# Start-up loads and transposes, take positions, and the final block's drain in a hand-synchronised convolution and MLP layer

A Trainium2 kernel in raw Bass, reviewed for correctness before it was run.

## The reference

~~~python
import jax
import jax.numpy as jnp
from jax import lax
import numpy as np
D_MODEL = 2048
BATCH = 1
SEQ = 512
DEPTH = 1
N_MIXERS = 4
HEAD_DIM = 128
N_HEADS = D_MODEL // HEAD_DIM
D_FF = 4 * D_MODEL
EPS = 1e-6
NEG = -1e30
BIG = 1e4
CONV_WIDTH = 3
NSA_KV_GROUPS = 4
NSA_HPG = N_HEADS // NSA_KV_GROUPS
CMP_LEN = 32
CMP_STRIDE = 16
SEL_LEN = 64
SEL_TOPK = 16
WINDOW = 512
Q_BLOCK = 128
SEL_Q_CHUNK = 64
POOL_WINDOWS = (2, 4, 8, 16)
POOL_GROUP = D_MODEL // len(POOL_WINDOWS)
NSA_IN_WIDTH = N_HEADS * HEAD_DIM + 6 * NSA_KV_GROUPS * HEAD_DIM + 3 * N_HEADS
kernel_name = 'hybrid_interleaved_conv_nsa_pool_stickbreak'
def rmsnorm(x, g):
    xf = x.astype(jnp.float32)
    y = xf * lax.rsqrt(jnp.mean(xf * xf, axis=-1, keepdims=True) + EPS)
    return (y * g.astype(jnp.float32)).astype(x.dtype)
def short_conv_mixer(h, w_in, conv_w, w_out):
    d = h.shape[-1]
    b_gate, c_gate, v = jnp.split(h @ w_in, 3, axis=-1)
    u = c_gate * v
    y = lax.conv_general_dilated(
        u, conv_w[:, None, :].astype(u.dtype), window_strides=(1,),
        padding=[(CONV_WIDTH - 1, 0)], dimension_numbers=('NWC', 'WIO', 'NWC'),
        feature_group_count=d)
    return (b_gate * y) @ w_out
def _compress(t, pos, w1, w2):
    bsz, seq, g, dh = t.shape
    n_c = (seq - CMP_LEN) // CMP_STRIDE + 1
    r = CMP_LEN // CMP_STRIDE
    chunks = t.reshape(bsz, seq // CMP_STRIDE, CMP_STRIDE, g, dh)
    blocks = jnp.concatenate([chunks[:, j:j + n_c] for j in range(r)], axis=2)
    blocks = blocks + pos[:, None, :].astype(t.dtype)
    flat = jnp.moveaxis(blocks, 3, 2).reshape(bsz, n_c, g, CMP_LEN * dh)
    return jax.nn.silu(flat @ w1) @ w2
def nsa_mixer(h, w_in, q_gain, k_gain, cmp_pos, cmp_w1, cmp_w2, w_out):
    bsz, seq, _ = h.shape
    H, G, hpg, dh = N_HEADS, NSA_KV_GROUPS, NSA_HPG, HEAD_DIM
    dt = h.dtype
    scale = dh ** -0.5
    offs = [int(o) for o in np.cumsum([H * dh] + [G * dh] * 6)]
    q, kc, vc, ks, vs, kw, vw, gates = jnp.split(h @ w_in, offs, axis=-1)
    q = rmsnorm(q.reshape(bsz, seq, G, hpg, dh), q_gain)
    pos_q = jnp.arange(seq)
    kcc = rmsnorm(_compress(kc.reshape(bsz, seq, G, dh), cmp_pos[0], cmp_w1[0], cmp_w2[0]), k_gain[0])
    vcc = _compress(vc.reshape(bsz, seq, G, dh), cmp_pos[1], cmp_w1[1], cmp_w2[1])
    n_c = kcc.shape[1]
    c_end = jnp.arange(n_c) * CMP_STRIDE + CMP_LEN - 1
    c_valid = (c_end[None, :] <= pos_q[:, None])[None, :, None, None, :]
    s_c = jnp.einsum('bqghd,bcgd->bqghc', q, kcc).astype(jnp.float32) * scale
    p_c = jnp.where(c_valid, jax.nn.softmax(jnp.where(c_valid, s_c, NEG), axis=-1), 0.0)
    o_cmp = jnp.einsum('bqghc,bcgd->bqghd', p_c.astype(dt), vcc)
    n_s = seq // SEL_LEN
    ci = np.arange(n_c)[:, None]
    sj = np.arange(n_s)[None, :]
    overlap = ((ci * CMP_STRIDE < (sj + 1) * SEL_LEN) &
               (ci * CMP_STRIDE + CMP_LEN > sj * SEL_LEN)).astype(np.float32)
    imp = jnp.einsum('bqgc,cs->bqgs', p_c.sum(axis=3), jnp.asarray(overlap))
    blk = jnp.arange(n_s)[None, :]
    cur = (pos_q // SEL_LEN)[:, None]
    forced = ((blk == 0) | (blk == cur) | (blk == cur - 1))[:, None, :]
    blk_valid = (blk * SEL_LEN <= pos_q[:, None])[:, None, :]
    imp = jnp.where(forced, BIG, jnp.where(blk_valid, imp, -BIG))
    k_top = min(SEL_TOPK, n_s)
    _, idx = lax.top_k(imp, k_top)
    ks_b = rmsnorm(ks.reshape(bsz, seq, G, dh), k_gain[1]).reshape(bsz, n_s, SEL_LEN, G, dh).transpose(0, 3, 1, 2, 4)
    vs_b = vs.reshape(bsz, n_s, SEL_LEN, G, dh).transpose(0, 3, 1, 2, 4)
    n_q = seq // SEL_Q_CHUNK
    q_ch = q.reshape(bsz, n_q, SEL_Q_CHUNK, G, hpg, dh).swapaxes(0, 1)
    idx_ch = idx.reshape(bsz, n_q, SEL_Q_CHUNK, G, k_top).swapaxes(0, 1)
    pos_ch = pos_q.reshape(n_q, SEL_Q_CHUNK)
    bi = jnp.arange(bsz)[:, None, None, None]
    gi = jnp.arange(G)[None, None, :, None]
    lane = jnp.arange(SEL_LEN)
    def sel_chunk(args):
        qc, ic, pc = args
        kg = ks_b[bi, gi, ic]
        vg = vs_b[bi, gi, ic]
        s = jnp.einsum('bcghd,bcgkld->bcghkl', qc, kg).astype(jnp.float32) * scale
        kpos = ic[..., None] * SEL_LEN + lane
        valid = (kpos <= pc[None, :, None, None, None])[:, :, :, None]
        s = jnp.where(valid, s, NEG)
        sh = s.shape
        p = jax.nn.softmax(s.reshape(sh[:4] + (sh[4] * sh[5],)), axis=-1).reshape(sh)
        return jnp.einsum('bcghkl,bcgkld->bcghd', p.astype(dt), vg)
    o_sel = lax.map(sel_chunk, (q_ch, idx_ch, pos_ch)).swapaxes(0, 1).reshape(bsz, seq, G, hpg, dh)
    nb = seq // Q_BLOCK
    nw = WINDOW // Q_BLOCK
    kwn = rmsnorm(kw.reshape(bsz, seq, G, dh), k_gain[2])
    kp = jnp.pad(kwn, ((0, 0), (WINDOW, 0), (0, 0), (0, 0))).reshape(bsz, nb + nw, Q_BLOCK, G, dh)
    vp = jnp.pad(vw.reshape(bsz, seq, G, dh), ((0, 0), (WINDOW, 0), (0, 0), (0, 0))).reshape(bsz, nb + nw, Q_BLOCK, G, dh)
    k_band = jnp.concatenate([kp[:, j:j + nb] for j in range(nw + 1)], axis=2)
    v_band = jnp.concatenate([vp[:, j:j + nb] for j in range(nw + 1)], axis=2)
    qpos = jnp.arange(nb)[:, None] * Q_BLOCK + jnp.arange(Q_BLOCK)[None, :]
    kpos = jnp.arange(nb)[:, None] * Q_BLOCK - WINDOW + jnp.arange((nw + 1) * Q_BLOCK)[None, :]
    w_valid = ((kpos[:, None, :] <= qpos[:, :, None]) & (qpos[:, :, None] - kpos[:, None, :] < WINDOW)
               & (kpos[:, None, :] >= 0))[None, :, :, None, None, :]
    qb = q.reshape(bsz, nb, Q_BLOCK, G, hpg, dh)
    s_w = jnp.einsum('bnqghd,bnkgd->bnqghk', qb, k_band).astype(jnp.float32) * scale
    p_w = jax.nn.softmax(jnp.where(w_valid, s_w, NEG), axis=-1)
    o_win = jnp.einsum('bnqghk,bnkgd->bnqghd', p_w.astype(dt), v_band).reshape(bsz, seq, G, hpg, dh)
    g = jax.nn.sigmoid(gates.astype(jnp.float32)).astype(dt).reshape(bsz, seq, G, hpg, 3)
    o = g[..., 0:1] * o_cmp + g[..., 1:2] * o_sel + g[..., 2:3] * o_win
    return o.reshape(bsz, seq, H * dh) @ w_out
def pool_mixer(h, w_grp, scale):
    bsz, seq, d = h.shape
    n_g = len(POOL_WINDOWS)
    hg = h.reshape(bsz, seq, n_g, POOL_GROUP).astype(jnp.float32)
    c0 = jnp.concatenate([jnp.zeros((bsz, 1, n_g, POOL_GROUP), jnp.float32), jnp.cumsum(hg, axis=1)], axis=1)
    win = jnp.array(POOL_WINDOWS)[None, :]
    pos = jnp.arange(seq)[:, None]
    lo = jnp.maximum(pos + 1 - win, 0)
    cnt = jnp.minimum(pos + 1, win).astype(jnp.float32)
    lower = c0[:, lo, jnp.arange(n_g)[None, :]]
    pooled = (c0[:, 1:] - lower) / cnt[None, :, :, None] - hg
    y = jnp.einsum('bsgc,gce->bsge', pooled.astype(h.dtype), w_grp).reshape(bsz, seq, d)
    return y * scale
def stick_breaking_mixer(h, w_in, q_gain, k_gain, w_out):
    bsz, seq, _ = h.shape
    H, dh = N_HEADS, HEAD_DIM
    q, k, v = jnp.split(h @ w_in, 3, axis=-1)
    q = rmsnorm(q.reshape(bsz, seq, H, dh), q_gain)
    k = rmsnorm(k.reshape(bsz, seq, H, dh), k_gain)
    v = v.reshape(bsz, seq, H, dh)
    nb = seq // Q_BLOCK
    qb = q.reshape(bsz, nb, Q_BLOCK, H, dh).swapaxes(0, 1)
    kpos = jnp.arange(seq)
    scale = dh ** -0.5
    def block(args):
        qc, i = args
        qpos = i * Q_BLOCK + jnp.arange(Q_BLOCK)
        z = jnp.einsum('bqhd,bkhd->bhqk', qc, k).astype(jnp.float32) * scale
        before = kpos[None, :] < qpos[:, None]
        log_1m = jnp.where(before, jax.nn.log_sigmoid(-z), 0.0)
        tail = lax.cumsum(log_1m, axis=3, reverse=True) - log_1m
        a = jnp.where(before, jnp.exp(jax.nn.log_sigmoid(z) + tail), 0.0)
        return jnp.einsum('bhqk,bkhd->bqhd', a.astype(v.dtype), v)
    o = lax.map(block, (qb, jnp.arange(nb))).swapaxes(0, 1).reshape(bsz, seq, H * dh)
    return o @ w_out
def squared_relu_mlp(h, w1, w2):
    a = jax.nn.relu(h @ w1)
    return (a * a) @ w2
def _n_layers_of(kind):
    return len(range(kind, DEPTH, N_MIXERS))
def setup_inputs(seed: int = 0) -> dict:
    key = jax.random.key(seed)
    ks = iter(jax.random.split(key, 32))
    f32 = jnp.float32
    D, dh, L = D_MODEL, HEAD_DIM, CMP_LEN
    nA, nB, nC, nD = (_n_layers_of(kd) for kd in range(N_MIXERS))
    def nrm(shape, fan_in, mult=1.0):
        return jax.random.normal(next(ks), shape, f32) * (mult * fan_in ** -0.5)
    def gain(shape):
        return 1.0 + 0.05 * jax.random.normal(next(ks), shape, f32)
    return {
        'x': jax.random.normal(next(ks), (BATCH, SEQ, D), f32),
        'mix_norm': gain((DEPTH, D)),
        'mlp_norm': gain((DEPTH, D)),
        'mlp_w1': nrm((DEPTH, D, D_FF), D),
        'mlp_w2': nrm((DEPTH, D_FF, D), D_FF),
        'conv_w_in': nrm((nA, D, 3 * D), D),
        'conv_w': nrm((nA, CONV_WIDTH, D), CONV_WIDTH),
        'conv_w_out': nrm((nA, D, D), D),
        'nsa_w_in': nrm((nB, D, NSA_IN_WIDTH), D),
        'nsa_q_gain': gain((nB, dh)),
        'nsa_k_gain': gain((nB, 3, dh)),
        'nsa_cmp_pos': 0.5 * jax.random.normal(next(ks), (nB, 2, L, dh), f32),
        'nsa_cmp_w1': nrm((nB, 2, L * dh, dh), L * dh),
        'nsa_cmp_w2': nrm((nB, 2, dh, dh), dh),
        'nsa_w_out': nrm((nB, N_HEADS * dh, D), N_HEADS * dh),
        'pool_w': nrm((nC, len(POOL_WINDOWS), POOL_GROUP, POOL_GROUP), POOL_GROUP),
        'pool_scale': gain((nC, D)),
        'sb_w_in': nrm((nD, D, 3 * N_HEADS * dh), D),
        'sb_q_gain': gain((nD, dh)),
        'sb_k_gain': gain((nD, dh)),
        'sb_w_out': nrm((nD, N_HEADS * dh, D), N_HEADS * dh),
    }
def reference(x, mix_norm, mlp_norm, mlp_w1, mlp_w2, conv_w_in, conv_w, conv_w_out,
              nsa_w_in, nsa_q_gain, nsa_k_gain, nsa_cmp_pos, nsa_cmp_w1, nsa_cmp_w2, nsa_w_out,
              pool_w, pool_scale, sb_w_in, sb_q_gain, sb_k_gain, sb_w_out):
    for i in range(DEPTH):
        kind, j = i % N_MIXERS, i // N_MIXERS
        h = rmsnorm(x, mix_norm[i])
        if kind == 0:
            y = short_conv_mixer(h, conv_w_in[j], conv_w[j], conv_w_out[j])
        elif kind == 1:
            y = nsa_mixer(h, nsa_w_in[j], nsa_q_gain[j], nsa_k_gain[j], nsa_cmp_pos[j],
                          nsa_cmp_w1[j], nsa_cmp_w2[j], nsa_w_out[j])
        elif kind == 2:
            y = pool_mixer(h, pool_w[j], pool_scale[j])
        else:
            y = stick_breaking_mixer(h, sb_w_in[j], sb_q_gain[j], sb_k_gain[j], sb_w_out[j])
        x = x + y
        x = x + squared_relu_mlp(rmsnorm(x, mlp_norm[i]), mlp_w1[i], mlp_w2[i])
    return x
_drawn_inputs = setup_inputs
def setup_inputs(seed=0):
    import zlib
    import numpy as np
    out = dict(_drawn_inputs(seed))
    spreads = {}
    factors = {}
    for name, (base, spread) in spreads.items():
        noise = np.random.default_rng([zlib.crc32(name.encode()), seed]).standard_normal(out[name].shape)
        drawn = base * np.exp(spread * noise) if base else spread * noise
        out[name] = jnp.asarray(drawn.astype(out[name].dtype))
    for name, factor in factors.items():
        out[name] = (out[name] * factor).astype(out[name].dtype)
    return out
~~~

## The kernel before

This version passed the check below.

~~~python
from contextlib import ExitStack
import concourse.bass as bass
from concourse import mybir
P = 128
F32 = mybir.dt.float32
F32R = mybir.dt.float32r
ALU = mybir.AluOpType
ACT = mybir.ActivationFunctionType
AX = mybir.AxisListType
EPS = 1e-6
KT = 16
BW = 512
NT = BW // P
RING = 4
GRAN = 4
TAKE_AT = (4, 6, 8, 10)
NRAW = 2
def conv_mlp_layer(nc, x, mix_norm, mlp_norm, w1, w2, conv_w_in, conv_w, conv_w_out, out):
    S, D = x.shape
    FF = w1.shape[1]
    CW = conv_w.shape[0]
    MT = S // P
    DT = D // P
    NQ = D // BW
    NC = FF // D
    assert S == BW and DT == KT and MT == NT and CW == 3 and NQ == 4
    IN0 = 0
    OUT0 = IN0 + 3 * NQ
    MLP0 = OUT0 + NQ
    NB = MLP0 + 2 * NQ * NC
    x_v = x.rearrange("(m p) d -> p m d", p=P)
    out_v = out.rearrange("(m p) d -> p m d", p=P)
    w_in_v = conv_w_in.rearrange("(k p) n -> p k n", p=P)
    w_out_v = conv_w_out.rearrange("(k p) n -> p k n", p=P)
    w1_v = w1.rearrange("(k p) n -> p k n", p=P)
    w2_v = w2.rearrange("(k p) n -> p k n", p=P)
    with ExitStack() as ctx:
        def sb(name, shape, dt):
            return ctx.enter_context(nc.sbuf_tensor(name, shape, dt))
        def sem(name):
            return ctx.enter_context(nc.semaphore(name))
        resid = sb("resid", [P, MT, D], F32)
        h_hi = sb("h_hi", [P, DT, S], F32R)
        h_lo = sb("h_lo", [P, DT, S], F32R)
        z_hi = sb("z_hi", [P, KT, S], F32R)
        z_lo = sb("z_lo", [P, KT, S], F32R)
        w_raw = sb("w_raw", [P, NRAW, GRAN, BW], F32)
        w_hi = sb("w_hi", [P, RING, BW], F32R)
        w_lo = sb("w_lo", [P, RING, BW], F32R)
        u_pad = sb("u_pad", [P, NT, CW - 1 + S], F32)
        tmp = sb("tmp", [P, 2, S], F32)
        rstd_b = sb("rstd_b", [P, S], F32)
        ident = sb("ident", [P, P], F32)
        cols = sb("cols", [P, (2 + CW) * DT], F32)
        sumsq = sb("sumsq", [P, MT, NQ], F32)
        stat = sb("stat", [P, 5, MT], F32)
        var, root, r0, r1, rstd = (stat[:, i, :] for i in range(5))
        ones = tmp[:, 0, 0:P]
        diag = tmp[:, 1, :].rearrange("p (m t) -> p m t", t=P)
        squares = tmp[:].rearrange("p a s -> p (a s)")
        rows = u_pad[:, 0, 0:P]
        NR = (2 + CW) * DT
        ps = [ctx.enter_context(nc.psum_tensor(f"ps{i}", [P, BW], F32)) for i in range(2 * NT)]
        x_in = [sem(f"x_in{m}") for m in range(MT)]
        rows_in = [sem(f"rows_in{i}") for i in range(3)]
        raw_in = [sem(f"raw_in{i}") for i in range(NRAW)]
        w_hi_ready = sem("w_hi_ready")
        w_lo_ready = sem("w_lo_ready")
        w_used = sem("w_used")
        bank_free = sem("bank_free")
        z_ready = sem("z_ready")
        turned = sem("turned")
        h_hi_ready = sem("h_hi_ready")
        h_lo_ready = sem("h_lo_ready")
        squared = sem("squared")
        var_ready = sem("var_ready")
        root_ready = sem("root_ready")
        diag_ready = sem("diag_ready")
        spread = sem("spread")
        rstd_ready = sem("rstd_ready")
        ident0 = sem("ident0")
        ident_ready = sem("ident_ready")
        cols_turned = sem("cols_turned")
        cols_ready = sem("cols_ready")
        summed = sem("summed")
        newton = sem("newton")
        conv_step = sem("conv_step")
        relu_step = sem("relu_step")
        u_ready = sem("u_ready")
        stored = sem("stored")
        mix_gain = cols[:, 0:DT]
        mlp_gain = cols[:, DT:2 * DT]
        def bank(b, i):
            return ps[NT * (b % 2) + i]
        block = ctx.enter_context(nc.Block())
        @block.sync
        def _(sp):
            for m in range(MT):
                sp.dma_start(resid[:, m, :], x_v[:, m, :]).then_inc(x_in[m], 16)
            def load_block(b, view, k0, c0, free=True):
                for g in range(KT // GRAN):
                    tile = view[:, bass.ds(k0 + GRAN * g, GRAN), bass.ds(c0, BW)]
                    if not isinstance(b, int):
                        tile = bass.AP(tile.tensor, sp.snap(tile.offset), tile.ap)
                    if free or g >= NRAW:
                        sp.wait_ge(w_lo_ready, KT * b + GRAN * (g + 1 - NRAW))
                    sp.dma_start(w_raw[:, g % NRAW, :, :], tile).then_inc(raw_in[g % NRAW], 16)
            for q in range(NQ):
                for j, part in enumerate((1, 2, 0)):
                    load_block(IN0 + 3 * q + j, w_in_v, 0, D * part + BW * q, free=q + j > 0)
            with sp.Fori(0, NQ) as n:
                load_block(OUT0 + n, w_out_v, 0, BW * n)
            with sp.Fori(0, NC) as c:
                with sp.Fori(0, NQ) as j:
                    load_block(MLP0 + 2 * NQ * c + j, w1_v, 0, D * c + BW * j)
                with sp.Fori(0, NQ) as n:
                    load_block(MLP0 + 2 * NQ * c + NQ + n, w2_v, KT * c, BW * n)
            for n in range(NQ):
                for m in range(MT):
                    sp.wait_ge(bank_free, NT * (NB - NQ + n) + m + 1)
                    sp.dma_start(out_v[:, m, BW * n:BW * (n + 1)],
                                 resid[:, m, BW * n:BW * (n + 1)]).then_inc(stored, 16)
            sp.wait_ge(stored, 16 * NQ * MT)
        @block.gpsimd
        def _(pool):
            pool.dma_start(rows[0:DT, :], mix_norm.rearrange("(k p) -> k p", p=P)).then_inc(rows_in[0], 16)
            pool.dma_start(rows[DT:2 * DT, :], mlp_norm.rearrange("(k p) -> k p", p=P)).then_inc(rows_in[1], 16)
            pool.dma_start(rows[2 * DT:NR, :], conv_w.rearrange("j (k p) -> (j k) p", p=P)).then_inc(rows_in[2], 16)
            nc.gpsimd.memset(ident[:], 0.0).then_inc(ident0, 1)
            pool.wait_ge(ident0, 1)
            nc.gpsimd.affine_select(out=ident[:], in_=ident[:], compare_op=ALU.not_equal, fill=1.0, base=0,
                                    pattern=[[-1, P]], channel_multiplier=1).then_inc(ident_ready, 1)
        @block.scalar
        def _(act):
            def split_hi(b, k, first=False):
                if k % GRAN == 0:
                    act.wait_ge(raw_in[k // GRAN % NRAW], 16 * (b * (KT // GRAN // NRAW) + k // (GRAN * NRAW) + 1))
                if not first or k >= RING:
                    act.wait_ge(w_used, KT * b + k + 1 - RING)
                nc.scalar.activation(w_hi[:, k % RING, :], w_raw[:, k // GRAN % NRAW, k % GRAN, :],
                                     ACT.Copy).then_inc(w_hi_ready, 1)
            squares_done = [0]
            def square(m, n, width):
                if squares_done[0]:
                    act.wait_ge(squared, squares_done[0])
                squares_done[0] += 1
                at = slice(width * n, width * (n + 1))
                nc.scalar.activation(squares[:, 0:width], resid[:, m, at], ACT.Square,
                                     accum_out=sumsq[:, m, n:n + 1]).then_inc(squared, 1)
            def h_part(kk, done, gain, bk):
                act.wait_ge(turned, done)
                nc.scalar.activation(h_hi[:, kk, :], ps[bk][:], ACT.Copy,
                                     scale=gain[:, kk:kk + 1]).then_inc(h_hi_ready, 1)
            for m in range(MT - 1):
                act.wait_ge(x_in[m], 16)
                square(m, 0, D // 2)
                square(m, 1, D // 2)
            act.wait_ge(cols_ready, 1)
            for k in range(KT):
                h_part(k, k + 1, mix_gain, NT + k % NT)
                split_hi(0, k, first=True)
                if k == 2:
                    act.wait_ge(x_in[MT - 1], 16)
                    square(MT - 1, 0, D // 2)
                    square(MT - 1, 1, D // 2)
                if k == 6:
                    act.wait_ge(var_ready, 1)
                    nc.scalar.activation(root, var, ACT.Sqrt).then_inc(root_ready, 1)
            with act.Fori(1, OUT0 + 1) as b:
                for k in range(KT):
                    split_hi(b, k)
            for n in range(NQ):
                b = OUT0 + 1 + n
                last = n == NQ - 1
                for k in range(KT):
                    split_hi(b, k)
                    m = k - (6 if last else 8)
                    if 0 <= m < MT:
                        act.wait_ge(bank_free, NT * (b - 1) + m + 1)
                        square(m, n, BW)
                    j = k - (8 if last else 11)
                    if 0 <= j < NT:
                        h_part(NT * n + j, DT + NT * n + j + 1, mlp_gain, NT * ((b - 1) % 2) + j)
                    if last and k == 13:
                        act.wait_ge(var_ready, 2)
                        nc.scalar.activation(root, var, ACT.Sqrt).then_inc(root_ready, 1)
            with act.Fori(MLP0 + 1, NB) as b:
                for k in range(KT):
                    split_hi(b, k)
        @block.vector
        def _(dve):
            def link(ins, on, value):
                ins.then_inc(on, 1)
                dve.wait_ge(on, value)
            def split_lo(b, k):
                dve.wait_ge(w_hi_ready, KT * b + k + 1)
                nc.vector.tensor_tensor(w_lo[:, k % RING, :], w_raw[:, k // GRAN % NRAW, k % GRAN, :],
                                        w_hi[:, k % RING, :].bitcast(F32), ALU.subtract).then_inc(w_lo_ready, 1)
            def h_part(kk, done, gain, bk):
                dve.wait_ge(h_hi_ready, done)
                nc.vector.scalar_tensor_tensor(out=h_lo[:, kk, :], in0=ps[bk][:], scalar=gain[:, kk:kk + 1],
                                               in1=h_hi[:, kk, :].bitcast(F32), op0=ALU.mult,
                                               op1=ALU.subtract).then_inc(h_lo_ready, 1)
            def mean_square(n, parts, done):
                dve.wait_ge(squared, done)
                link(nc.vector.tensor_reduce(rstd, sumsq[:, :, 0:parts], AX.X, ALU.add), summed, n)
                nc.vector.tensor_scalar(var, rstd, 1.0 / D, EPS, ALU.mult, ALU.add).then_inc(var_ready, 1)
                nc.vector.memset(ones, 1.0)
            def rstd_diagonals(n):
                dve.wait_ge(root_ready, n)
                link(nc.vector.reciprocal(r0, root), newton, 5 * n - 4)
                link(nc.vector.tensor_tensor(r1, r0, r0, ALU.mult), newton, 5 * n - 3)
                link(nc.vector.tensor_tensor(r1, r1, var, ALU.mult), newton, 5 * n - 2)
                link(nc.vector.tensor_scalar(r1, r1, -0.5, 1.5, ALU.mult, ALU.add), newton, 5 * n - 1)
                link(nc.vector.tensor_tensor(rstd, r0, r1, ALU.mult), newton, 5 * n)
                for m in range(MT):
                    ins = nc.vector.tensor_scalar(diag[:, m, :], ident[:], rstd[:, m:m + 1], None, ALU.mult)
                ins.then_inc(diag_ready, 1)
            def rstd_copy(n):
                dve.wait_ge(spread, n)
                nc.vector.tensor_copy(rstd_b[:], ps[NT][:]).then_inc(rstd_ready, 1)
            def take_c(b, i, bk, q):
                nc.vector.tensor_tensor(u_pad[:, i, CW - 1:], bk, rstd_b[:], ALU.mult).then_inc(bank_free, 1)
            def take_v(b, i, bk, q):
                link(nc.vector.tensor_tensor(tmp[:, 0, :], bk, rstd_b[:], ALU.mult), bank_free, NT * b + (i + 1))
                link(nc.vector.tensor_tensor(u_pad[:, i, CW - 1:], u_pad[:, i, CW - 1:], tmp[:, 0, :], ALU.mult),
                     u_ready, NT * q + (i + 1))
            def split_z(value, idx, on, count, ready):
                link(nc.vector.tensor_copy(z_hi[:, bass.ds(idx, 1), :], value), on, count)
                link(nc.vector.tensor_tensor(z_lo[:, bass.ds(idx, 1), :], value,
                                             z_hi[:, bass.ds(idx, 1), :].bitcast(F32), ALU.subtract), z_ready, ready)
            def take_b(b, i, bk, q):
                done = 5 * NT * q + 5 * i
                t, y = tmp[:, 0, :], tmp[:, 1, :]
                def taps(j):
                    return cols[:, bass.ds(NT * q + ((2 + j) * DT + i), 1)]
                link(nc.vector.tensor_tensor(t, bk, rstd_b[:], ALU.mult), bank_free, NT * b + (i + 1))
                link(nc.vector.tensor_scalar(y, u_pad[:, i, 0:S], taps(0), None, ALU.mult), conv_step, done + 1)
                for j in (1, 2):
                    link(nc.vector.scalar_tensor_tensor(out=y, in0=u_pad[:, i, j:j + S], scalar=taps(j), in1=y,
                                                        op0=ALU.mult, op1=ALU.add), conv_step, done + (1 + j))
                link(nc.vector.tensor_tensor(y, y, t, ALU.mult), conv_step, done + 4)
                split_z(tmp[:, 1:2, :], NT * q + i, conv_step, done + 5, NT * q + (i + 1))
            def take_up(b, i, bk, c, j):
                done = 2 * KT * c + (2 * NT * j + 2 * i)
                link(nc.vector.tensor_tensor(tmp[:, 0, :], bk, rstd_b[:], ALU.mult), bank_free, NT * b + (i + 1))
                link(nc.vector.scalar_tensor_tensor(out=tmp[:, 1, :], in0=tmp[:, 0, :], scalar=0.0, in1=tmp[:, 0, :],
                                                    op0=ALU.max, op1=ALU.mult), relu_step, done + 1)
                split_z(tmp[:, 1:2, :], NT * j + i, relu_step, done + 2, KT * c + (NT * j + (KT + i + 1)))
            def take_resid(m, bk, n):
                at = resid[:, m, bass.ds(BW * n, BW)]
                nc.vector.tensor_tensor(at, bk, at, ALU.add).then_inc(bank_free, 1)
            def block_step(b, parity, take):
                for k in range(KT):
                    split_lo(b + 1, k)
                    if k in TAKE_AT:
                        i = TAKE_AT.index(k)
                        if i == 0:
                            dve.wait_ge(w_used, KT * (b + 1))
                        take(i, ps[NT * parity + i][:])
            dve.wait_ge(cols_turned, 1)
            nc.vector.tensor_copy(cols[:], ps[0][:, 0:NR]).then_inc(cols_ready, 1)
            nc.vector.memset(u_pad[:, :, 0:CW - 1], 0.0)
            dve.wait_ge(cols_ready, 1)
            for k in range(KT):
                h_part(k, k + 1, mix_gain, NT + k % NT)
                split_lo(0, k)
                if k == 5:
                    mean_square(1, 2, 2 * MT)
                if k == 7:
                    rstd_diagonals(1)
            rstd_copy(1)
            with dve.Fori(0, NQ // 2) as two:
                for sub in range(2):
                    for t, take in enumerate((take_c, take_v, take_b)):
                        q = 2 * two + sub
                        b = 6 * two + (3 * sub + t)
                        block_step(b, (3 * sub + t) % 2, lambda i, bk: take(b, i, bk, q))
            for n in range(NQ):
                b = OUT0 + n
                last = n == NQ - 1
                for k in range(KT):
                    split_lo(b + 1, k)
                    if k == 4:
                        dve.wait_ge(w_used, KT * (b + 1))
                    for m in range(MT):
                        if k == (4 + m // 2 if last else 4 + m):
                            take_resid(m, ps[NT * (b % 2) + m][:], n)
                    j = k - (9 if last else 12)
                    if 0 <= j < NT:
                        h_part(NT * n + j, DT + NT * n + j + 1, mlp_gain, NT * (b % 2) + j)
                    if last and k == 12:
                        mean_square(2, NQ, 2 * MT + MT * NQ)
                    if last and k == 13:
                        rstd_diagonals(2)
            rstd_copy(2)
            def up_pair(c, half):
                for sub in range(2):
                    j = 2 * half + sub
                    b = 2 * NQ * c + (2 * half + (MLP0 + sub))
                    block_step(b, sub, lambda i, bk: take_up(b, i, bk, c, j))
            def down_step(c, n, sub):
                b = 2 * NQ * c + (n + (MLP0 + NQ))
                block_step(b, sub, lambda i, bk: take_resid(i, bk, n))
            def down_pair(c, half):
                for sub in range(2):
                    down_step(c, 2 * half + sub, sub)
            with dve.Fori(0, NC - 1) as c:
                with dve.Fori(0, NQ // 2) as half:
                    up_pair(c, half)
                with dve.Fori(0, NQ // 2) as half:
                    down_pair(c, half)
            with dve.Fori(0, NQ // 2) as half:
                up_pair(NC - 1, half)
            down_pair(NC - 1, 0)
            down_step(NC - 1, NQ - 2, 0)
            dve.wait_ge(w_used, KT * NB)
            for m in range(MT):
                take_resid(m, ps[NT + m][:], NQ - 1)
        @block.tensor
        def _(pe):
            def turn(kk, bk):
                for m in range(MT):
                    mm = nc.tensor.transpose(ps[bk][:, P * m:P * (m + 1)], resid[:, m, P * kk:P * (kk + 1)], ident[:])
                mm.then_inc(turned, 1)
            def spread_rstd(n):
                pe.wait_ge(diag_ready, n)
                for m in range(MT):
                    mm = nc.tensor.matmul(ps[NT][:, P * m:P * (m + 1)], ones, diag[:, m, :], start=True, stop=True)
                mm.then_inc(spread, 1)
            def products(b, k, parity, act_moving):
                pe.wait_ge(w_lo_ready, KT * b + (k + 1))
                for i in range(NT):
                    part = slice(P * i, P * (i + 1))
                    o = ps[NT * parity + i][:]
                    whi, wlo = w_hi[:, k % RING, :], w_lo[:, k % RING, :]
                    if act_moving:
                        pairs = ((wlo[:, part], h_hi[:, k, :]), (whi[:, part], h_lo[:, k, :]),
                                 (whi[:, part], h_hi[:, k, :]))
                    else:
                        pairs = ((z_lo[:, k, part], whi), (z_hi[:, k, part], wlo), (z_hi[:, k, part], whi))
                    for j, (stationary, moving) in enumerate(pairs):
                        mm = nc.tensor.matmul(o, stationary, moving, start=(k == 0 and j == 0),
                                              stop=(k == KT - 1 and j == 2))
                mm.then_inc(w_used, 1)
            def banks_free(b):
                pe.wait_ge(bank_free, NT * (b - 1))
            def whole_block(b, parity, act_moving):
                banks_free(b)
                for k in range(KT):
                    products(b, k, parity, act_moving)
            for s in rows_in:
                pe.wait_ge(s, 16)
            pe.wait_ge(ident_ready, 1)
            nc.tensor.transpose(ps[0][:, 0:NR], rows[0:NR, :], ident[0:NR, 0:NR]).then_inc(cols_turned, 1)
            for m in range(MT):
                pe.wait_ge(x_in[m], 16)
            for k in range(3):
                turn(k, NT + k)
            pe.wait_ge(cols_ready, 1)
            for k in range(KT):
                pe.wait_ge(h_lo_ready, k + 1)
                products(0, k, 0, True)
                if k + 3 < KT:
                    turn(k + 3, NT + (k + 3) % NT)
                if k == KT - 2:
                    spread_rstd(1)
            pe.wait_ge(rstd_ready, 1)
            for k in range(KT):
                products(1, k, 1, True)
            with pe.Fori(1, OUT0 // 2) as two:
                for sub in range(2):
                    whole_block(2 * two + sub, sub, True)
            for n in range(NQ):
                b = OUT0 + n
                banks_free(b)
                if n > 1:
                    pe.wait_ge(h_lo_ready, DT + NT * (n - 1))
                for k in range(KT):
                    if n == 0:
                        pe.wait_ge(z_ready, k + 1)
                    if n > 0 and k == 8:
                        pe.wait_ge(bank_free, NT * b)
                        for j in range(NT):
                            turn(NT * (n - 1) + j, NT * ((b - 1) % 2) + j)
                    products(b, k, b % 2, False)
            pe.wait_ge(h_lo_ready, DT + NT * (NQ - 1))
            banks_free(MLP0)
            for k in range(KT):
                if k == 6:
                    pe.wait_ge(bank_free, NT * MLP0)
                    for j in range(NT):
                        turn(NT * (NQ - 1) + j, NT + j)
                pe.wait_ge(h_lo_ready, DT + k + 1)
                products(MLP0, k, 0, True)
                if k == KT - 2:
                    spread_rstd(2)
            pe.wait_ge(rstd_ready, 2)
            whole_block(MLP0 + 1, 1, True)
            def up_half(c, half):
                for sub in range(2):
                    whole_block(2 * NQ * c + (2 * half + (MLP0 + sub)), sub, True)
            def down_half(c, half):
                for sub in range(2):
                    b = 2 * NQ * c + (2 * half + (MLP0 + NQ + sub))
                    banks_free(b)
                    for k in range(KT):
                        if sub == 0:
                            pe.wait_ge(z_ready, KT * (c + 1) + (k + 1))
                        products(b, k, sub, False)
            up_half(0, 1)
            with pe.Fori(0, NC - 1) as c:
                with pe.Fori(0, NQ // 2) as half:
                    down_half(c, half)
                with pe.Fori(0, NQ // 2) as half:
                    up_half(c + 1, half)
            with pe.Fori(0, NQ // 2) as half:
                down_half(NC - 1, half)
_INS = ['x', 'mix_norm', 'mlp_norm', 'mlp_w1', 'mlp_w2', 'conv_w_in', 'conv_w', 'conv_w_out']
def kernel(**inputs):
    import numpy as _np
    import concourse.bacc as _bacc
    from concourse import mybir as _mybir
    from concourse.bass_utils import run_bass_kernel_spmd as _run
    nc = _bacc.Bacc("TRN2", target_bir_lowering=False, num_devices=1)
    arrays, args = {}, []
    for name in _INS:
        a = _np.ascontiguousarray(inputs[name])[0]
        arrays[f"in_{name}"] = a
        args.append(nc.dram_tensor(f"in_{name}", a.shape, _mybir.dt.from_np(a.dtype), kind="ExternalInput").ap())
    shape = inputs['x'].shape
    out = nc.dram_tensor("out", shape[1:], _mybir.dt.float32, kind="ExternalOutput").ap()
    conv_mlp_layer(nc, *args, out)
    r = _run(nc, [arrays], core_ids=[0])
    return r.results[0]["out"].reshape(shape)
~~~

## The change

The edit shortens both ends of the kernel and evens out the middle. At the start, the first weight granule arrives as four separate 128x512 loads with their own semaphores, the gain and tap rows load from the ScalarE queue, and the first four transposes begin as each slice of x lands. In the steady state, the four PSUM takes are spread further apart among the weight splits. At the end, the last four k-steps run one output tile at a time, so VectorE can add each tile and the store can leave while TensorE works on the next.

~~~diff
--- before.py
+++ after.py
@@ -12,9 +12,9 @@
 BW = 512
 NT = BW // P
 RING = 4
 GRAN = 4
-TAKE_AT = (4, 6, 8, 10)
+TAKE_AT = (4, 7, 10, 13)
 NRAW = 2
 def conv_mlp_layer(nc, x, mix_norm, mlp_norm, w1, w2, conv_w_in, conv_w, conv_w_out, out):
     S, D = x.shape
     FF = w1.shape[1]
@@ -62,12 +62,14 @@
         NR = (2 + CW) * DT
         ps = [ctx.enter_context(nc.psum_tensor(f"ps{i}", [P, BW], F32)) for i in range(2 * NT)]
         x_in = [sem(f"x_in{m}") for m in range(MT)]
         rows_in = [sem(f"rows_in{i}") for i in range(3)]
+        first_in = [sem(f"first_in{k}") for k in range(GRAN)]
         raw_in = [sem(f"raw_in{i}") for i in range(NRAW)]
         w_hi_ready = sem("w_hi_ready")
         w_lo_ready = sem("w_lo_ready")
         w_used = sem("w_used")
+        last_tile = sem("last_tile")
         bank_free = sem("bank_free")
         z_ready = sem("z_ready")
         turned = sem("turned")
         h_hi_ready = sem("h_hi_ready")
@@ -98,8 +100,12 @@
             for m in range(MT):
                 sp.dma_start(resid[:, m, :], x_v[:, m, :]).then_inc(x_in[m], 16)
             def load_block(b, view, k0, c0, free=True):
                 for g in range(KT // GRAN):
+                    if not free and g == 0:
+                        for k in range(GRAN):
+                            sp.dma_start(w_raw[:, 0, k, :], view[:, k, c0:c0 + BW]).then_inc(first_in[k], 16)
+                        continue
                     tile = view[:, bass.ds(k0 + GRAN * g, GRAN), bass.ds(c0, BW)]
                     if not isinstance(b, int):
                         tile = bass.AP(tile.tensor, sp.snap(tile.offset), tile.ap)
                     if free or g >= NRAW:
@@ -122,20 +128,20 @@
                                  resid[:, m, BW * n:BW * (n + 1)]).then_inc(stored, 16)
             sp.wait_ge(stored, 16 * NQ * MT)
         @block.gpsimd
         def _(pool):
-            pool.dma_start(rows[0:DT, :], mix_norm.rearrange("(k p) -> k p", p=P)).then_inc(rows_in[0], 16)
-            pool.dma_start(rows[DT:2 * DT, :], mlp_norm.rearrange("(k p) -> k p", p=P)).then_inc(rows_in[1], 16)
-            pool.dma_start(rows[2 * DT:NR, :], conv_w.rearrange("j (k p) -> (j k) p", p=P)).then_inc(rows_in[2], 16)
             nc.gpsimd.memset(ident[:], 0.0).then_inc(ident0, 1)
             pool.wait_ge(ident0, 1)
             nc.gpsimd.affine_select(out=ident[:], in_=ident[:], compare_op=ALU.not_equal, fill=1.0, base=0,
                                     pattern=[[-1, P]], channel_multiplier=1).then_inc(ident_ready, 1)
         @block.scalar
         def _(act):
             def split_hi(b, k, first=False):
-                if k % GRAN == 0:
-                    act.wait_ge(raw_in[k // GRAN % NRAW], 16 * (b * (KT // GRAN // NRAW) + k // (GRAN * NRAW) + 1))
+                if first and k < GRAN:
+                    act.wait_ge(first_in[k], 16)
+                elif k % GRAN == 0:
+                    slot = k // GRAN % NRAW
+                    act.wait_ge(raw_in[slot], 16 * (b * (KT // GRAN // NRAW) + (k // (GRAN * NRAW) + (slot > 0))))
                 if not first or k >= RING:
                     act.wait_ge(w_used, KT * b + k + 1 - RING)
                 nc.scalar.activation(w_hi[:, k % RING, :], w_raw[:, k // GRAN % NRAW, k % GRAN, :],
                                      ACT.Copy).then_inc(w_hi_ready, 1)
@@ -150,8 +156,11 @@
             def h_part(kk, done, gain, bk):
                 act.wait_ge(turned, done)
                 nc.scalar.activation(h_hi[:, kk, :], ps[bk][:], ACT.Copy,
                                      scale=gain[:, kk:kk + 1]).then_inc(h_hi_ready, 1)
+            act.dma_start(rows[0:DT, :], mix_norm.rearrange("(k p) -> k p", p=P)).then_inc(rows_in[0], 16)
+            act.dma_start(rows[DT:2 * DT, :], mlp_norm.rearrange("(k p) -> k p", p=P)).then_inc(rows_in[1], 16)
+            act.dma_start(rows[2 * DT:NR, :], conv_w.rearrange("j (k p) -> (j k) p", p=P)).then_inc(rows_in[2], 16)
             for m in range(MT - 1):
                 act.wait_ge(x_in[m], 16)
                 square(m, 0, D // 2)
                 square(m, 1, D // 2)
@@ -313,36 +322,40 @@
             with dve.Fori(0, NQ // 2) as half:
                 up_pair(NC - 1, half)
             down_pair(NC - 1, 0)
             down_step(NC - 1, NQ - 2, 0)
-            dve.wait_ge(w_used, KT * NB)
             for m in range(MT):
+                dve.wait_ge(last_tile, m + 1)
                 take_resid(m, ps[NT + m][:], NQ - 1)
         @block.tensor
         def _(pe):
+            def turn_tile(kk, bk, m):
+                return nc.tensor.transpose(ps[bk][:, P * m:P * (m + 1)], resid[:, m, P * kk:P * (kk + 1)], ident[:])
             def turn(kk, bk):
                 for m in range(MT):
-                    mm = nc.tensor.transpose(ps[bk][:, P * m:P * (m + 1)], resid[:, m, P * kk:P * (kk + 1)], ident[:])
+                    mm = turn_tile(kk, bk, m)
                 mm.then_inc(turned, 1)
             def spread_rstd(n):
                 pe.wait_ge(diag_ready, n)
                 for m in range(MT):
                     mm = nc.tensor.matmul(ps[NT][:, P * m:P * (m + 1)], ones, diag[:, m, :], start=True, stop=True)
                 mm.then_inc(spread, 1)
+            def tile_products(k, i, parity, act_moving):
+                part = slice(P * i, P * (i + 1))
+                whi, wlo = w_hi[:, k % RING, :], w_lo[:, k % RING, :]
+                if act_moving:
+                    pairs = ((wlo[:, part], h_hi[:, k, :]), (whi[:, part], h_lo[:, k, :]),
+                             (whi[:, part], h_hi[:, k, :]))
+                else:
+                    pairs = ((z_lo[:, k, part], whi), (z_hi[:, k, part], wlo), (z_hi[:, k, part], whi))
+                for j, (stationary, moving) in enumerate(pairs):
+                    mm = nc.tensor.matmul(ps[NT * parity + i][:], stationary, moving, start=(k == 0 and j == 0),
+                                          stop=(k == KT - 1 and j == 2))
+                return mm
             def products(b, k, parity, act_moving):
                 pe.wait_ge(w_lo_ready, KT * b + (k + 1))
                 for i in range(NT):
-                    part = slice(P * i, P * (i + 1))
-                    o = ps[NT * parity + i][:]
-                    whi, wlo = w_hi[:, k % RING, :], w_lo[:, k % RING, :]
-                    if act_moving:
-                        pairs = ((wlo[:, part], h_hi[:, k, :]), (whi[:, part], h_lo[:, k, :]),
-                                 (whi[:, part], h_hi[:, k, :]))
-                    else:
-                        pairs = ((z_lo[:, k, part], whi), (z_hi[:, k, part], wlo), (z_hi[:, k, part], whi))
-                    for j, (stationary, moving) in enumerate(pairs):
-                        mm = nc.tensor.matmul(o, stationary, moving, start=(k == 0 and j == 0),
-                                              stop=(k == KT - 1 and j == 2))
+                    mm = tile_products(k, i, parity, act_moving)
                 mm.then_inc(w_used, 1)
             def banks_free(b):
                 pe.wait_ge(bank_free, NT * (b - 1))
             def whole_block(b, parity, act_moving):
@@ -354,16 +367,18 @@
             pe.wait_ge(ident_ready, 1)
             nc.tensor.transpose(ps[0][:, 0:NR], rows[0:NR, :], ident[0:NR, 0:NR]).then_inc(cols_turned, 1)
             for m in range(MT):
                 pe.wait_ge(x_in[m], 16)
-            for k in range(3):
-                turn(k, NT + k)
+                for k in range(NT):
+                    mm = turn_tile(k, NT + k, m)
+                    if m == MT - 1:
+                        mm.then_inc(turned, 1)
             pe.wait_ge(cols_ready, 1)
             for k in range(KT):
                 pe.wait_ge(h_lo_ready, k + 1)
                 products(0, k, 0, True)
-                if k + 3 < KT:
-                    turn(k + 3, NT + (k + 3) % NT)
+                if k + NT < KT:
+                    turn(k + NT, NT + k % NT)
                 if k == KT - 2:
                     spread_rstd(1)
             pe.wait_ge(rstd_ready, 1)
             for k in range(KT):
@@ -413,10 +428,18 @@
                 with pe.Fori(0, NQ // 2) as half:
                     down_half(c, half)
                 with pe.Fori(0, NQ // 2) as half:
                     up_half(c + 1, half)
-            with pe.Fori(0, NQ // 2) as half:
-                down_half(NC - 1, half)
+            down_half(NC - 1, 0)
+            whole_block(NB - 2, 0, False)
+            banks_free(NB - 1)
+            for k in range(KT - RING):
+                products(NB - 1, k, 1, False)
+            pe.wait_ge(w_lo_ready, KT * NB)
+            for i in range(NT):
+                for k in range(KT - RING, KT):
+                    mm = tile_products(k, i, 1, False)
+                mm.then_inc(last_tile, 1)
 _INS = ['x', 'mix_norm', 'mlp_norm', 'mlp_w1', 'mlp_w2', 'conv_w_in', 'conv_w', 'conv_w_out']
 def kernel(**inputs):
     import numpy as _np
     import concourse.bacc as _bacc
~~~

## The check

The check is the build for the chip, then a run in the instruction-level simulator with its race detector on. The run must end, and the outputs must be finite and agree with the reference within bounds. The ways it can end:

A. it passes
B. a data race: two accesses to the same memory (SBUF, PSUM or DRAM) that nothing orders, a PSUM bank conflict among them
C. a semaphore race: a wait that different increments can meet, or an increment or clear that is not ordered with a wait and can change what the wait sees
D. deadlock or hang: instructions wait on each other for ever, whether the build finds the cycle, the simulator stops, or the run times out
E. NaN or inf turns up in an output or on the way
F. wrong values: finite, but they differ from the reference by more than the check allows
G. a read of memory that was never written or still holds another tile's data, or an access out of bounds
H. the build refuses the kernel: no space, an operand or instruction that the hardware rules do not allow, or a check of the builder such as low-precision accumulation
I. the chip stops the program with an error

## The review, before the run

With NC = 4, the blocks are IN0 = 0, OUT0 = 12, MLP0 = 16 and NB = 48. Block 47 has parity 1.

**Final block (most rewritten).**
- The last four k-steps no longer increment `w_used`, so it stops at 16·47 + 12.
- The largest ScalarE wait is `KT * b + k + 1 - RING` at b = 47, k = 15, which is 16·47 + 12. It is met exactly.
- The largest VectorE wait is `KT * (b + 1)` in `block_step` with b = 46, which is 16·47. The old wait for `KT * NB` is removed.
- `pe.wait_ge(w_lo_ready, KT * NB)` needs only splits that depend on products k ≤ 11. VectorE finishes those splits before its first `last_tile` wait, so there is no cycle.
- RING = 4, so k = 12..15 occupy all four slots together and nothing overwrites them afterwards.
- `last_tile` rises once per bank, after that bank's k = 15 product. VectorE reads `ps[NT + m]` while TensorE writes a later bank.
- `start` is false for these products, so accumulation continues.
- `banks_free(47)` needs 184, supplied by the takes of block 45.
- `whole_block(NB - 2, 0, False)` drops the `z_ready` waits, but block 44 already waited for every z tile on the same engine.
- Store waits still end at 4·47 + m + 1.

**Raw-slot counts.**
- Block 0, granule 0 now signals `first_in[k]`, so slot 0 is one increment short for the whole run.
- The new wait for slot 0 is 16·(2b + k//8). Block 0, k = 8 needs 16 (granule 2). Block 1, k = 0 needs 32.
- Slot 1 keeps its +1 through `(slot > 0)`.
- Only the first block has `free=False`, and ScalarE uses `first=True` only there.
- Granule 2 reuses slot 0 after `w_lo_ready` ≥ 4. That covers all four small loads and both readers, because `split_lo` waits on `w_hi_ready`.
- Two loads on one `raw_in` semaphore are never in flight together. The SP wait implies that the earlier load was consumed.

**Opening transposes.**
- Four are now issued ahead, into ps4..ps7. Each tile reads `resid[:, m, ...]` after `x_in[m]`.
- `turned` rises four times in k order at m = 3. PSUM writes land in issue order, so each increment covers its bank.
- In the loop, `turn(k + NT, NT + k % NT)` reuses the bank of h tile k after `h_lo_ready` ≥ k + 1, which also implies ScalarE's read.
- The total is still 16, so the later `DT + ...` counts hold.
- `spread_rstd(1)` writes ps4 at k = 14. Its last tenant, tile 12, was released at k = 12.
- Products of block 0 use ps0..ps3, after `cols_ready`.
- `split_hi(0, k)` and `turned` both need at most product k−4, so the prologue cannot lock.

**Take positions (4, 7, 10, 13).**
- All four takes of block b precede `split_lo(b + 1, 15)`, and TensorE needs that split before it can reach block b + 2. `banks_free` is therefore still met.
- In the first down block, and in the first output block, z tile 15 is made after split 13. TensorE needs it at k = 15. Split 13 needs only product 9, so there is no cycle.
- The first take stays at 4. `split_lo(1, 4)` implies `w_used` ≥ 17, which follows the `rstd_ready` wait, so `rstd_b` is ordered for `take_c`.
- `tmp` and `u_pad` are still chained by `link`.

**Row loads.** They are plain fp32 copies, legal from the ScalarE queue under the Trainium skill's "DMA: Bandwidth & Descriptors". Each has its own semaphore. VectorE's pad memset of `u_pad` follows `cols_turned`, hence both the loads and the transpose.

**Resources and numerics.** Five semaphores are added, about 38 in all. PSUM still uses eight 2 KiB tensors. Product order within each bank is unchanged, so results are unchanged.

**Least trusted place:** the slot-0 offset together with `w_used` ending at exactly the last required value. Either would hang if off by one; both match.

Chances: A 93%, B 2%, C 1%, D 2%, E 0.3%, F 0.7%, G 0.3%, H 0.6%, I 0.1%.

Forecast: A.

## The result

The version passed the check.

## Which parts matter

Each of these was run through the same check:

- the change without its part at lines 126 to 154 (from `pool.dma_start(rows[0:DT, :], mix_norm.rearrange("(k p) -> k p", p=P))`) of the kernel before: deadlocked ("DeadlockException: Deadlock detected! / simulate(): machine quiescent with 54 timeline(s) still parked — deadlock: /   core 0 I-3226: parked on DeviceAcquire { device: Engine { engine: PE, component: WAIT_STAGE }, role: OTHER, parts: DeviceParts { mask: 65535, mode: 0 } }")

## Why

**Slot-0 counts.** This is the one place where a run with a part left out speaks. In the changed `load_block`, granule 0 of block 0 signals `first_in[k]`, so `raw_in[0]` first rises at granule 2. Two lines keep ScalarE in step.
- `if first and k < GRAN: act.wait_ge(first_in[k], 16)` serves the first four splits.
- The `(slot > 0)` term lowers every later slot-0 wait by 16. Block 0 at k = 8 needs 16, and block 1 at k = 0 needs 32. These are exactly the increments issued by then.

The run without lines 126 to 154 keeps the old wait, `16 * (b * (KT // GRAN // NRAW) + k // (GRAN * NRAW) + 1)`, and it deadlocked. The code gives this cycle:
1. ScalarE, after its first `h_part`, waits in `split_hi(0, 0)` for `raw_in[0]` ≥ 16.
2. The first load that can supply this is SP's granule 2. In SP's order it stands after the four small loads, granule 1 and a wait for `w_lo_ready` ≥ 4.
3. VectorE raises `w_lo_ready` first in `split_lo(0, 0)`, which waits for `w_hi_ready` ≥ 1.
4. ScalarE would raise `w_hi_ready` with the activation behind its own blocked wait.

TensorE is a victim: `products(0, 0, ...)` waits for `w_lo_ready` ≥ 1. The printed line shows one parked PE entry out of 54 and names no semaphore, so the cycle is read from the code. The part also moves the row loads, but without it they only return to the queue used by the passing version before. The missing change to ScalarE's waits explains the deadlock.

The opposite slip, a slot-0 wait 16 too low, would let ScalarE read `w_raw` while granule 2 is still landing. That is a data race (not run).

**The final block.** `products(NB - 1, k, 1, False)` runs for k = 0..11, so `w_used` ends at 16·47 + 12 = 764.
- ScalarE's last wait, in `split_hi(47, 15)`, is for 764. It is met with nothing to spare.
- VectorE then finishes split 15, and `pe.wait_ge(w_lo_ready, KT * NB)` sees 768.
- Holding back five k-steps instead of four would stop `w_used` at 763. Split 15 and TensorE would then wait on each other (not run).
- Keeping the old `dve.wait_ge(w_used, KT * NB)` would hang, since 768 is never reached (not run).

Each bank's four held-back products end in `mm.then_inc(last_tile, 1)`, and VectorE waits for `m + 1` before reading `ps[NT + m]`. While VectorE reads that bank, TensorE writes only later ones.

**Opening transposes.** Four banks now hold tiles 0..3 ahead. `turn(k + NT, NT + k % NT)` overwrites the bank of tile k after `pe.wait_ge(h_lo_ready, k + 1)` and the products of step k. VectorE's `h_part` for tile k had waited for `h_hi_ready`, so ScalarE's read is covered too. The margin is zero: if one more tile were turned ahead, no wait would order the overwrite after the last read of its bank (not run). `spread_rstd(1)` at k = 14 writes ps4, whose last tile, 12, was released by the wait at k = 12.

**Later takes.** With `TAKE_AT = (4, 7, 10, 13)`, the last z tile of an up or take_b sequence is made after split 13 of the next block. That split needs `w_used` only through product 9, while TensorE asks for z tile 15 at k = 15. No cycle forms.

**Numerics.** For each bank, k and the three products per k keep their order, and `start` is set only at k = 0. Holding back tiles changes the interleaving of banks, not any sum.

**Not settled.** No run isolates the tail, the transposes, the take positions or the row-load move. For these the evidence is the passing run and the counts above.

## On a chip

The pass does not show that the shorter start-up and the staggered tail save time on a chip; nothing shown measures that. `last_tile` and `turned` each let one increment stand for several earlier TensorE instructions. The Trainium skill's "TensorE: Matmul & The Clock Gate" supports this, stating that matmuls start and finish in program order on silicon.

## The review in hindsight

The forecast was right. The deciding step was the raw-slot section: it noticed that slot 0 is "one increment short for the whole run" and checked the new wait at block 0, k = 8 and at block 1, k = 0. The run with lines 126 to 154 left out, which lacks the offset, the `first_in` waits and the row-load move together, deadlocked; by the code the missing wait changes account for that. The review had named the offset among the least trusted places. The `w_used` arithmetic, 16·47 + 12 on both sides, closed the other one.

One sentence is too broad: "Either would hang if off by one; both match." A slot-0 wait one load too high hangs, but one load too low would let ScalarE read `w_raw` before the load lands, which is a race. Both directions of the count deserve a line. The forecast does not depend on this.

## What to carry to other kernels

When one load of a ring is moved to its own semaphore, recount every later wait on the old semaphore, because it stays one increment short for the whole run. Here the run with the old wait against the new loads deadlocked, and the code places it at the first split: the first load that could meet it stood behind a wait on that split's own result. When a final block stops signalling a counter, find the largest wait on that counter on each engine and check that the last increment reaches it.
